# Decode-token attention: score and value matmuls regrouped into stacked 32-row products, with the pacing of that side work and of the first query statistics

A Trainium2 kernel in Tile, reviewed for correctness before it was run.

## The reference

~~~python
import math
import jax, jax.numpy as jnp
from jax import lax
import numpy as np
D_MODEL = 1024
BATCH = 1
SEQ = 1024
DEPTH = 2
DEC_BATCH = 8
DEC_SEQ = 1
PAST_LEN = 1024
PAGE_SIZE = 128
N_MIXERS = 2
N_A = (DEPTH + 1) // 2
N_B = DEPTH // 2
D_RNN = D_MODEL
LRU_BLOCKS = 4
LRU_BW = D_RNN // LRU_BLOCKS
LRU_C = 8.0
CONV_W = 4
N_HEADS = 16
N_KV = 4
GROUP = N_HEADS // N_KV
HEAD_DIM = 64
Q_DIM = N_HEADS * HEAD_DIM
KV_DIM = N_KV * HEAD_DIM
QKV_DIM = Q_DIM + 2 * KV_DIM
WINDOW = 128
BLOCK = WINDOW
D_FF = 4 * D_MODEL
RMS_EPS = 1e-6
NEG_INF = -1e30
kernel_name = "hybrid_rglru_swa_sink_decoder_step"
def rms_norm(x, g):
    xf = x.astype(jnp.float32)
    y = xf * lax.rsqrt(jnp.mean(xf * xf, axis=-1, keepdims=True) + RMS_EPS)
    return (y * g.astype(jnp.float32)).astype(x.dtype)
def causal_conv(x, prev, w, b):
    t = x.shape[1]
    xp = jnp.concatenate([prev.astype(x.dtype), x], axis=1)
    y = xp[:, 0:t] * w[0]
    for k in range(1, CONV_W):
        y = y + xp[:, k:k + t] * w[k]
    return y + b, xp[:, t:]
def rg_lru(x, h0, w_a, b_a, w_x, b_x, lam):
    n, t, _ = x.shape
    f32 = jnp.float32
    xf = x.astype(f32)
    xb = xf.reshape(n, t, LRU_BLOCKS, LRU_BW)
    r = jax.nn.sigmoid(jnp.einsum('ntkb,kbc->ntkc', xb, w_a.astype(f32)).reshape(n, t, D_RNN) + b_a.astype(f32))
    i = jax.nn.sigmoid(jnp.einsum('ntkb,kbc->ntkc', xb, w_x.astype(f32)).reshape(n, t, D_RNN) + b_x.astype(f32))
    log_a = -LRU_C * r * jax.nn.softplus(-lam.astype(f32))
    a = jnp.exp(log_a)
    u = jnp.sqrt(-jnp.expm1(2.0 * log_a)) * (i * xf)
    def step(h, au):
        a_t, u_t = au
        h = a_t * h + u_t
        return h, h
    h_last, hs = lax.scan(step, h0.astype(f32), (a.swapaxes(0, 1), u.swapaxes(0, 1)))
    return hs.swapaxes(0, 1).astype(x.dtype), h_last.astype(h0.dtype)
def recurrent_block(x, h0, conv_prev, w_in, conv_w, conv_b, w_a, b_a, w_x, b_x, lam, w_out):
    u = x @ w_in
    gate, xr = jnp.split(u, 2, axis=-1)
    xc, conv_new = causal_conv(xr, conv_prev, conv_w, conv_b)
    y, h_new = rg_lru(xc, h0, w_a, b_a, w_x, b_x, lam)
    return (y * jax.nn.gelu(gate)) @ w_out, h_new, conv_new
def qkv_heads(x, w_qkv, q_g, k_g):
    n, t, _ = x.shape
    q, k, v = jnp.split(x @ w_qkv, [Q_DIM, Q_DIM + KV_DIM], axis=-1)
    q = rms_norm(q.reshape(n, t, N_KV, GROUP, HEAD_DIM), q_g)
    k = rms_norm(k.reshape(n, t, N_KV, HEAD_DIM), k_g)
    v = v.reshape(n, t, N_KV, HEAD_DIM)
    return q, k, v
def alibi_slopes():
    h = jnp.arange(1, N_HEADS + 1, dtype=jnp.float32)
    return jnp.exp2(-8.0 * h / N_HEADS).reshape(N_KV, GROUP)
def sink_attention(q, k, v, dist, mask, sinks):
    s = jnp.einsum('...qkgd,...skd->...kgqs', q, k).astype(jnp.float32) * (HEAD_DIM ** -0.5)
    s = s - alibi_slopes()[:, :, None, None] * dist.astype(jnp.float32)
    s = jnp.where(mask, s, NEG_INF)
    sink = sinks.astype(jnp.float32).reshape(N_KV, GROUP)[:, :, None, None]
    m = jnp.maximum(jnp.max(s, axis=-1, keepdims=True), sink)
    e = jnp.exp(s - m)
    p = e / (jnp.sum(e, axis=-1, keepdims=True) + jnp.exp(sink - m))
    return jnp.einsum('...kgqs,...skd->...qkgd', p.astype(v.dtype), v)
def swa_prompt(x, w_qkv, q_g, k_g, sinks, w_out, w_buf):
    n, t, _ = x.shape
    nb = t // BLOCK
    q, k, v = qkv_heads(x, w_qkv, q_g, k_g)
    qb = q.reshape(n, nb, BLOCK, N_KV, GROUP, HEAD_DIM)
    def with_prev(z):
        zb = z.reshape(n, nb, BLOCK, N_KV, HEAD_DIM)
        prev = jnp.pad(zb, ((0, 0), (1, 0), (0, 0), (0, 0), (0, 0)))[:, :-1]
        return jnp.concatenate([prev, zb], axis=2)
    qi = jnp.arange(BLOCK)[:, None]
    si = jnp.arange(2 * BLOCK)[None, :]
    dist = qi + BLOCK - si
    key_pos = jnp.arange(nb)[:, None, None] * BLOCK + si[None] - BLOCK
    mask = (dist >= 0) & (dist < WINDOW) & (key_pos >= 0)
    o = sink_attention(qb, with_prev(k), with_prev(v), dist, mask[:, None, None], sinks)
    y = o.reshape(n, t, Q_DIM) @ w_out
    return y, k[:, t - w_buf:], v[:, t - w_buf:]
def swa_sample(x, k_cache, v_cache, w_qkv, q_g, k_g, sinks, w_out):
    n, s, _ = x.shape
    w_buf = k_cache.shape[1]
    q, k, v = qkv_heads(x, w_qkv, q_g, k_g)
    k_all = jnp.concatenate([k_cache.astype(k.dtype), k], axis=1)
    v_all = jnp.concatenate([v_cache.astype(v.dtype), v], axis=1)
    q_pos = PAST_LEN + jnp.arange(s)
    k_pos = jnp.concatenate([PAST_LEN - w_buf + jnp.arange(w_buf), q_pos])
    dist = q_pos[:, None] - k_pos[None, :]
    mask = (dist >= 0) & (dist < WINDOW)
    o = sink_attention(q, k_all, v_all, dist, mask, sinks)
    y = o.reshape(n, s, Q_DIM) @ w_out
    return y, k_all[:, s:], v_all[:, s:]
def sq_relu_mlp(x, w_up, w_down):
    return jnp.square(jax.nn.relu(x @ w_up)) @ w_down
def setup_inputs(seed: int = 0) -> dict:
    key = jax.random.key(seed)
    ks = jax.random.split(key, 24)
    f32 = jnp.float32
    w_buf = min(WINDOW, PAST_LEN)
    def nrm(k, shape, scale):
        return jax.random.normal(k, shape, f32) * scale
    u = jax.random.uniform(ks[15], (N_A, D_RNN), f32, minval=0.9, maxval=0.999)
    a_base = u ** (1.0 / LRU_C)
    lam = jnp.log(a_base) - jnp.log1p(-a_base)
    return {
        "x_prompt": nrm(ks[0], (BATCH, SEQ, D_MODEL), 1.0),
        "x_sample": nrm(ks[1], (DEC_BATCH, DEC_SEQ, D_MODEL), 1.0),
        "state_rglru_h": nrm(ks[2], (N_A, DEC_BATCH, D_RNN), 0.5),
        "state_rglru_conv": nrm(ks[3], (N_A, DEC_BATCH, CONV_W - 1, D_RNN), 1.0),
        "cache_swa_k": nrm(ks[4], (N_B, DEC_BATCH, w_buf, N_KV, HEAD_DIM), 1.0),
        "cache_swa_v": nrm(ks[5], (N_B, DEC_BATCH, w_buf, N_KV, HEAD_DIM), 1.0),
        "norm_mix_g": 1.0 + nrm(ks[6], (DEPTH, D_MODEL), 0.02),
        "norm_mlp_g": 1.0 + nrm(ks[7], (DEPTH, D_MODEL), 0.02),
        "lru_w_in": nrm(ks[8], (N_A, D_MODEL, 2 * D_RNN), D_MODEL ** -0.5),
        "lru_conv_w": nrm(ks[9], (N_A, CONV_W, D_RNN), CONV_W ** -0.5),
        "lru_conv_b": nrm(ks[10], (N_A, D_RNN), 0.01),
        "lru_w_a": nrm(ks[11], (N_A, LRU_BLOCKS, LRU_BW, LRU_BW), LRU_BW ** -0.5),
        "lru_b_a": nrm(ks[12], (N_A, D_RNN), 0.01),
        "lru_w_x": nrm(ks[13], (N_A, LRU_BLOCKS, LRU_BW, LRU_BW), LRU_BW ** -0.5),
        "lru_b_x": nrm(ks[14], (N_A, D_RNN), 0.01),
        "lru_lambda": lam,
        "lru_w_out": nrm(ks[16], (N_A, D_RNN, D_MODEL), D_RNN ** -0.5),
        "attn_w_qkv": nrm(ks[17], (N_B, D_MODEL, QKV_DIM), D_MODEL ** -0.5),
        "attn_q_norm": 1.0 + nrm(ks[18], (N_B, HEAD_DIM), 0.02),
        "attn_k_norm": 1.0 + nrm(ks[19], (N_B, HEAD_DIM), 0.02),
        "attn_sinks": nrm(ks[20], (N_B, N_HEADS), 0.5),
        "attn_w_out": nrm(ks[21], (N_B, Q_DIM, D_MODEL), Q_DIM ** -0.5),
        "mlp_w_up": nrm(ks[22], (DEPTH, D_MODEL, D_FF), D_MODEL ** -0.5),
        "mlp_w_down": nrm(ks[23], (DEPTH, D_FF, D_MODEL), 0.7 * D_FF ** -0.5),
    }
def reference(x_prompt, x_sample, state_rglru_h, state_rglru_conv, cache_swa_k, cache_swa_v,
              norm_mix_g, norm_mlp_g,
              lru_w_in, lru_conv_w, lru_conv_b, lru_w_a, lru_b_a, lru_w_x, lru_b_x, lru_lambda, lru_w_out,
              attn_w_qkv, attn_q_norm, attn_k_norm, attn_sinks, attn_w_out,
              mlp_w_up, mlp_w_down):
    n_p = x_prompt.shape[0]
    w_buf = cache_swa_k.shape[2]
    yp, ys = x_prompt, x_sample
    h_p_list, c_p_list, k_p_list, v_p_list = [], [], [], []
    h_s_list, c_s_list, k_s_list, v_s_list = [], [], [], []
    for layer in range(DEPTH):
        j = layer // N_MIXERS
        hp = rms_norm(yp, norm_mix_g[layer])
        hs = rms_norm(ys, norm_mix_g[layer])
        if layer % N_MIXERS == 0:
            params = (lru_w_in[j], lru_conv_w[j], lru_conv_b[j], lru_w_a[j], lru_b_a[j],
                      lru_w_x[j], lru_b_x[j], lru_lambda[j], lru_w_out[j])
            h0 = jnp.zeros((n_p, D_RNN), state_rglru_h.dtype)
            c0 = jnp.zeros((n_p, CONV_W - 1, D_RNN), hp.dtype)
            mp, h_p, c_p = recurrent_block(hp, h0, c0, *params)
            ms, h_s, c_s = recurrent_block(hs, state_rglru_h[j], state_rglru_conv[j], *params)
            h_p_list.append(h_p); c_p_list.append(c_p)
            h_s_list.append(h_s); c_s_list.append(c_s)
        else:
            mp, k_p, v_p = swa_prompt(hp, attn_w_qkv[j], attn_q_norm[j], attn_k_norm[j],
                                      attn_sinks[j], attn_w_out[j], w_buf)
            ms, k_s, v_s = swa_sample(hs, cache_swa_k[j], cache_swa_v[j], attn_w_qkv[j], attn_q_norm[j],
                                      attn_k_norm[j], attn_sinks[j], attn_w_out[j])
            k_p_list.append(k_p); v_p_list.append(v_p)
            k_s_list.append(k_s); v_s_list.append(v_s)
        yp = yp + mp
        ys = ys + ms
        yp = yp + sq_relu_mlp(rms_norm(yp, norm_mlp_g[layer]), mlp_w_up[layer], mlp_w_down[layer])
        ys = ys + sq_relu_mlp(rms_norm(ys, norm_mlp_g[layer]), mlp_w_up[layer], mlp_w_down[layer])
    return (yp, ys,
            jnp.stack(h_p_list), jnp.stack(c_p_list), jnp.stack(k_p_list), jnp.stack(v_p_list),
            jnp.stack(h_s_list), jnp.stack(c_s_list), jnp.stack(k_s_list), jnp.stack(v_s_list))
_drawn_inputs = setup_inputs
def setup_inputs(seed=0):
    import zlib
    import numpy as np
    out = dict(_drawn_inputs(seed))
    spreads = {}
    factors = {'norm_mlp_g': 2.911,
     'lru_b_a': 25.613,
     'lru_b_x': 8.0,
     'attn_q_norm': 45.392,
     'attn_k_norm': 7.856,
     'attn_sinks': 200.0}
    for name, (base, spread) in spreads.items():
        noise = np.random.default_rng([zlib.crc32(name.encode()), seed]).standard_normal(out[name].shape)
        drawn = base * np.exp(spread * noise) if base else spread * noise
        out[name] = __import__('jax').numpy.asarray(drawn.astype(out[name].dtype))
    for name, factor in factors.items():
        out[name] = (out[name] * factor).astype(out[name].dtype)
    return out
~~~

## The kernel before

This version passed the check below.

Parts that the change does not touch are left out, as marked.

~~~python
import math
from contextlib import ExitStack
import numpy as np
import concourse.bass as bass
import concourse.tile as tile
from concourse import mybir
from concourse._compat import with_exitstack
F32 = mybir.dt.float32
F32R = mybir.dt.float32r
AF = mybir.ActivationFunctionType
ALU = mybir.AluOpType
PSUM = bass.MemoryType.PSUM
P = 128
D = 1024
M8 = D // P
SEQ = 1024
NS = 8
T = SEQ + NS
CH = T // 3
NCH = 3
DFF = 4096
NB = SEQ // P
HALF = T // 2
NCK = 5
NSP = [14, 15]
CHUNKS = [[range(3 * c, min(3 * c + 3, 14)) for c in range(NCK)],
          [[14, 0, 1]] + [range(3 * c - 1, 3 * c + 2) for c in range(1, NCK)]]
KEPT = [None, 14]
RQ = 2 * P * 3
QT = T // 4
KCOLS = [slice(c * CH, (c + 1) * CH) for c in range(NCH)]
QCOLS = [slice(0, 3 * P), slice(3 * P, 6 * P), slice(6 * P, T)]
NPAIR = DFF // (2 * P)
EPS = 1e-6
MASKED = 256.0 * 1e30
SLOPES = [2.0 ** (-8.0 * (h + 1) / 16.0) for h in range(16)]
HEAD_PERM = [((2 * (t // 4) + u) * 4 + t % 4) for t in range(8) for u in range(2)]
VEC = {}
# ... lines 39 to 47 left out
NVEC = _off
C_DIST, C_ID, C_BLK = 0, 256, 384
NCONST = 512
LRU = [(s[0], int(s[1])) for s in (
    "c1 c0 x4 g0 c2 c3 r0 c4 x5 s0 g1 c5 r1 x7 x6 s1 g2 r2 s2 c7 o5 c6 o0 o1 o3 g3 r3 s3 o6 o2 o4 o7").split()]
@with_exitstack
def trunk(ctx: ExitStack, tc: tile.TileContext, I, O):
    nc = tc.nc
    pe, act, dve, pool, sp = nc.tensor, nc.scalar, nc.vector, nc.gpsimd, nc.sync
    cp = ctx.enter_context(tc.tile_pool(name="cp", bufs=1))
    ap = ctx.enter_context(tc.tile_pool(name="ap", bufs=33))
    wp = ctx.enter_context(tc.tile_pool(name="wp", bufs=12))
    rp = ctx.enter_context(tc.tile_pool(name="rp", bufs=2))
# ... lines 61 to 65 left out
    def swap_banks(name):
        open_banks.close()
        psum["pool"] = open_banks.enter_context(tc.tile_pool(name=name, bufs=8, space=PSUM, reuse_waits="tile"))
    swap_banks("p0")
    def swap_small(name, bufs, width=CH):
# ... lines 71 to 73 left out
        small["pool"] = open_small.enter_context(tc.tile_pool(name=name, bufs=bufs, reuse_waits="tile"))
# ... lines 75 to 79 left out
    def A(s="a"):
        return ap.tile([P, T], F32, tag="A", name=nm(s))
    def W(s="w"):
        return wp.tile([P, T], F32, tag="W", name=nm(s))
    def S(s="s", n=CH):
        t = small["pool"].tile([P, small["width"]], F32, tag="S", name=nm(s))
        return t if n == small["width"] else t[:, :n]
    BANKS = {"N": 1, "P": 3, "S": 2, "T": 1, "O": 1}
    ring = ["P", "P", "P", "S", "S", "T", "O"]
    turn = [0]
    def B(tag=None):
# ... lines 91 to 93 left out
        return psum["pool"].tile([P, 512], F32, tag=tag, bufs=BANKS[tag], name=nm("b" + tag))
    def DB(tag):
        return psum["pool"].tile([P, 1024], F32, tag="D" + tag, bufs=2 if tag == "G" else 1, name=nm("bD"))
# ... lines 97 to 104 left out
    con = cp.tile([P, NCONST], F32, name="con")
    ones = cp.tile([P, P], F32, name="ones")
    pool.memset(ones, 1.0 / D)
    vec = cp.tile([P, NVEC], F32, name="vec")
    aux = cp.tile([P, CH], F32, name="aux")
# ... lines 110 to 121 left out
    def fetch(n):
        while len(raws) < min(n, len(units)):
# ... lines 124 to 127 left out
            if not direct:
                raws.append(small["pool"].tile([P, RQ], F32, tag="Q", name=nm("raw")))
            elif name[:2] == "ds" and j >= 2:
                raws.append(A("raw"))
            else:
                raws.append(rp.tile([P, D], F32, tag="R", name=nm("raw")))
# ... lines 134 to 149 left out
    loaded = {}
    def add_units(name, src, n, alloc=lambda j: W):
        for j in range(n):
            units.append((name, j, src[j], alloc(j)))
# ... lines 154 to 189 left out
    def passes(w, x):
        (wh, wl), (xh, xl) = w, x
        return ((wh, xh), (wh, xl), (wl, xh))
    def mm_steps(outs, w, xs, chunks, col=lambda k: k * P, ks=None):
        nk = len(xs)
        for k in ks or range(nk):
# ... lines 196 to 268 left out
    def pin_tables():
        tc.keep_in_program_order(act.preload_act_table_set("natural_log_exp_and_others"))
    def down_steps(w, srcs, xs, gname, hs, before=None, after=None, col=lambda m, k: k * P, early=0):
        for c in range(NCH):
            ssq = SumSq() if gname else None
# ... lines 274 to 330 left out
    def out_proj(name, srcs, xsrc, gname, r, spill, **kw):
        xs, ws = [], []
        def grow(n):
            while len(xs) < n:
                xs.append(A("x"))
                sp.dma_start(xs[-1], xsrc[len(xs) - 1])
        def need(n, x=True):
            while len(ws) < n:
                ws.append(unit(name, len(ws), 0))
# ... lines 340 to 387 left out
    BY = {1: ("A11", "B11"), 2: ("A12", "B21"), 3: ("S4", "B22"), 4: ("A22", "T4"),
          5: ("S1", "T1"), 6: ("S2", "T2"), 7: ("S3", "T3")}
    LOOK = 4
    ORDER = (1, 2, 6, 7, 5, 4, 3)
    FINAL = (1, 2, 6, 7, 5, 3, 4)
    LASTS = (("up", NPAIR - 1), ("dn", 4 * NCK - 1))
    SOON = (8, 9, 10, 11, 12, 13, 15)
    PROG = [("up", q, i) for q in (0, 1) for i in (1, 2)] + [("up", q, i) for i in (3, 7, 6, 5, 4) for q in (0, 1)]
    PROG += [("up", q, i) for q in range(2, NPAIR) for i in (FINAL if ("up", q) in LASTS else ORDER)]
    NUP = len(PROG)
    PROG += [("dn", b, i) for b in range(4 * NCK) for i in (FINAL if ("dn", b) in LASTS else ORDER)]
    SUMS = {"S1": ("A21", "A22", ALU.add), "S2": ("S1", "A11", ALU.subtract),
# ... lines 400 to 469 left out
    PLACE = {n: slice(k * HALF, (k + 1) * HALF) for k, n in enumerate(("B11", "T3", "B21", "B22", "T1", "T2", "T4"))}
# ... lines 471 to 488 left out
    def sums_of(e, o, to):
        t = small["pool"].tile([P, T], F32, tag="U", name=nm("ts"))
# ... lines 491 to 503 left out
    def sums_kept(e, o, ops):
        t = small["pool"].tile([P, T], F32, tag="U", name=nm("ts"))
# ... lines 506 to 523 left out
    def mlp_products(layer, tok, pw, r, spill, acc, gnext, after):
# ... lines 525 to 534 left out
        for n, (kind, q, i) in enumerate(PROG):
# ... lines 536 to 555 left out
            d = z["g"] if i in (1, 5, 6) else z[7] if i == 4 else z.get(i, z["g"])
            with ExitStack() as s:
                if final and i != 1:
                    s.enter_context(tc.issue_after(last["product"]))
                last["product"] = product(d, alone, wt, (tok if up else ahead).ops[x] if up else ahead.ops[q // 4][x])
            e, o, g = z["e"], z["o"], inner(z["g"])
            e0, e1, o0, o1 = [quarters(t[:, h]) for t in (e, o) for h in (H0, H1)]
            if i in (1, 6, 5) or i == 3:
                t, f = {1: (e0, g), 6: (o0, g), 5: (o1, g), 3: (e1, inner(d))}[i]
                with tc.high_priority():
                    last["copy"] = act.copy(t, f).ins
            if i == 2:
                dve.tensor_tensor(e0, inner(d), e0, ALU.add)
# ... lines 569 to 572 left out
            elif i == 4:
                dve.tensor_tensor(o0, inner(d), o0, ALU.add)
            ready = {4: "o", 3: "" if alone and not final else "e", 5: "e" if 3 in z else ""}.get(i, "")
            if ready and up:
                t = z[ready]
# ... lines 578 to 588 left out
            if i == (4 if 3 in z else 3):
                if up and q == KEPT[layer]:
                    stores.append(sums_kept(e, o, ahead.ops[0]))
                elif up and q < nsp:
                    stores.append(sums_of(e, o, hsum[layer][q]))
                del st[q]
            pw.look(n)
            for g in stores:
                next(g, None)
            if up and q == NPAIR - 1:
                k = ORDER.index(i)
                ahead.fetch(0, (3 if KEPT[layer] is None else 2) * (k + 1), n)
                ahead.split(n)
            elif not up:
                c, k = q // 4, 7 * (q % 4) + ORDER.index(i)
                ahead.split(n)
                if c + 1 < NCK:
                    ahead.fetch(c + 1, 8 * k // 20 if k <= 20 else 8 + 3 * (k - 20), n)
                else:
                    if k < rest:
                        raw.append(last_tile(k))
                    if k in (11, 15, 19, 23) and raw:
                        with tc.issue_after(last["copy"]):
                            hs.append(op_at(*raw.pop(0)))
        swap_banks(f"pd{layer}")
        swap_small(f"s{layer + 1}", *((9,) if layer else (8, QCOLS[0].stop)))
        ws = [unit(f"ds{layer}", j, min(2, rest - 1 - j)) for j in range(rest)]
        hn = [(A("hh"), A("hl")) for _ in range(M8)] if gnext else None
        run(down_steps(lambda m: ws, hs, xs, gnext, hn, after=after, col=lambda m, k: m * P))
        return hn
    def attention(hs):
        qg = cp.tile([P, 1], F32, name="qg")
        kg = cp.tile([P, 1], F32, name="kg")
        nsink = cp.tile([P, 16], F32, name="nsink")
        nsink_row = cp.tile([P, 1], F32, name="nsink_row")
        dve.tensor_scalar(qg, V("qg"), 0.0625, None, ALU.mult)
        dve.tensor_scalar(kg, V("kg"), -0.5, None, ALU.mult)
        dve.tensor_scalar(nsink, VV("sinks"), -1.0, None, ALU.mult)
        dve.tensor_scalar(nsink_row, V("sink_row"), -1.0, None, ALU.mult)
        qrow = aux[:, 0:P]
        qblk = qrow.rearrange("p (n t u i) -> p n t u i", n=NS, t=2, u=2)
        pool.memset(qrow, 0.0)
        ks = aux[:, P:P + 2 * NS].rearrange("p (t n) -> p t n", t=2)
        den = [cp.tile([P, 4], F32, name=f"den{i}") for i in range(4)]
        fac = [cp.tile([P, 6 * NB], F32, name=f"fac{i}") for i in range(3)]
        halves = blk[:, 0:P:P // 2]
        def take_out(o):
            s, x = S("sq"), S("x")
            act.activation(s, o, AF.Square)
            act.copy(x, o)
            return s, x
        def qk_norm(sx, gcol):
            s, x = sx
            st = B("N")[:, :CH]
            pe.matmul(st, lhsT=blk, rhs=s, start=True, stop=True)
            r = rstd_m2(st)
            dve.scalar_tensor_tensor(x, x, gcol, r, ALU.mult, ALU.mult)
            return x
# ... lines 647 to 649 left out
        def parts(x):
# ... lines 651 to 653 left out
            return hi, x
        def factors_of(y, x, st, q):
            act.activation(q, st, AF.Ln, bias=eps)
            act.activation(y, q, AF.Exp, scale=-0.5)
            act.activation(q, y, AF.Square)
            dve.scalar_tensor_tensor(q, st, eps, q, ALU.add, ALU.mult)
            dve.scalar_tensor_tensor(y, q, -3.0, y, ALU.add, ALU.mult)
            dve.scalar_tensor_tensor(x, st, eps, y, ALU.add, ALU.mult)
        def q_take(t, c, ps):
            p, i = divmod(t, 4)
            sl = QCOLS[c]
            n = sl.stop - sl.start
            if c == 0:
                qs[t] = (A("q0"), A("q1"))
            s, hi, lo = S("sq", n), S("hi", n), S("lo", n)
            act.activation(s, ps, AF.Square)
            act.activation(r_(hi), ps, AF.Identity, scale=qg[:, 0:1])
            dve.scalar_tensor_tensor(r_(lo), ps, qg[:, 0:1], hi, ALU.mult, ALU.subtract)
            if c == 2:
                for u in range(2):
                    h = slice(64 * u, 64 * u + 64)
                    dve.tensor_copy(qblk[h, :, p, u, i], ps[h, SEQ - sl.start:T - sl.start])
            for u, (own, other) in enumerate(((lower, upper), (upper, lower))):
                sp.dma_start(qs[t][u][own, sl], hi[own, :])
                sp.dma_start(qs[t][u][other, sl], lo[own, :])
            return s
        stq = {}
        def q_stats(t, c, s):
            stq.setdefault(t, []).append(s)
            if c < 2:
                return
            st, ss, chain = B("N"), stq.pop(t), None
            for b in (6, 7, 0, 1, 2, 3, 4, 5):
                r, j = divmod(b, 4)
                with ExitStack() as x:
                    if chain:
                        x.enter_context(tc.issue_after(chain))
                    chain = pe.matmul(st[32 * j:32 * j + 32, r * P:r * P + P], lhsT=blk[:, 0:P:4], rhs=ss[b // 3][:, b % 3 * P:b % 3 * P + P],
                                      start=True, stop=True).ins
            sb = S("sts", 256)
            act.copy(sb, st[:, 0:256])
            def rest():
                for r in range(2):
                    pe.transpose(st[:, 256 + r * P:256 + r * P + P], sb[:, r * P:r * P + P], ident)
                sums = st[:, 256:512].rearrange("p (b x) -> p b x", x=32)[:, :, 0:32:16]
                y, x, q = (fac[t % 3][:, 2 * NB * k:2 * NB * k + 2 * NB].rearrange("p (b u) -> p b u", u=2) for k in range(3))
                factors_of(y, x, sums, q)
# ... lines 701 to 704 left out
        def q_evac(t, c, ps):
# ... lines 706 to 708 left out
            else:
                stats0.append(lambda: stats0.append(q_stats(t, c, s)))
        def k_evac(p, c, sx):
            if c == 0:
                kst[p] = [(A("kh"), A("kl")) for _ in range(2)]
            k = qk_norm(sx, kg[:, 0:1])
            if c == 2:
# ... lines 716 to 719 left out
                pool.tensor_copy(ks[:, p, :], k[:, SEQ - o:T - o])
            for n, x in enumerate(parts(k)):
                for u, own in enumerate((lower, upper)):
                    for half in (lower, upper):
                        sp.dma_start(kst[p][u][n][half, cs(c)], x[own, :])
        done = {("q", 0), ("k", 0)}
        def proj_steps(tag, w, cols, take, evac):
            ps = [B("P")[:, :sl.stop - sl.start] for sl in cols]
            for k in range(M8):
                for a, (wt, xt) in enumerate(passes(w, hs[k])):
                    for c, sl in enumerate(cols):
                        pe.matmul(ps[c], lhsT=r_(wt[:, k * P:k * P + P]), rhs=r_(xt[:, sl]),
                                  start=(k == 0 and a == 0), stop=(k == M8 - 1 and a == 2))
                    yield
            sx = [take(c, o) for c, o in enumerate(ps)]
            yield
            for c in range(NCH):
                evac(c, sx[c])
                yield
            done.add(tag)
        v_tiles = [(W("vh"), W("vl")) for _ in range(2)]
        vnew = tc.dram_tile([2, D], F32, name="vnew")
        def vblk(b, p):
            return [x[:, b * P:b * P + P] for x in v_tiles[p]]
        def v_proj():
            w = [unit("v", 0, 1), unit("v", 1, 1)]
            def mms(o, sl):
                n = 0
                for k in range(M8):
                    wh, wl = w[k // 4]
                    xh, xl = hs[k]
                    ws = slice((k % 4) * 256, (k % 4) * 256 + 256)
                    for xt, wt in ((xh, wh), (xh, wl), (xl, wh)):
                        pe.matmul(o, lhsT=r_(xt[:, sl]), rhs=r_(wt[:, ws]), start=(n == 0), stop=(n == 3 * M8 - 1))
                        n += 1
            for b2 in range(NB // 2):
                ps = B("S")
                for j in range(2):
                    b = 2 * b2 + j
                    mms(ps[:, j * 256:j * 256 + 256], slice(b * P, b * P + P))
                for p in range(2):
                    hi, lo = [x[:, 2 * b2 * P:2 * b2 * P + 2 * P].rearrange("p (b d) -> p b d", b=2) for x in v_tiles[p]]
                    v = ps.rearrange("p (b q d) -> p b q d", b=2, q=2)[:, :, p, :]
                    act.copy(r_(hi), v)
                    dve.tensor_tensor(r_(lo), v, hi, ALU.subtract)
                if b2 in (1, 2):
                    stats0.pop()()
                if b2 == 3:
                    vo = S("vo")
                    act.copy(vo[:, :256], ps[:, 256:512])
                    sp.dma_start(O["v"], vo[:, :256])
            ps = B("T")
            mms(ps[:NS, :256], slice(SEQ, T))
            vo = S("vo")
            act.copy(vo[:NS, :256], ps[:NS, :256])
            sp.dma_start(vnew.rearrange("h (n j) -> (h n) j", n=4), vo[:NS, :256])
        bias2 = A("bias")
        ses = [W("se"), W("se")]
        ses = [x[:, h * 514:h * 514 + 514].rearrange("p (u k) -> p u k", u=2) for x in ses for h in range(2)]
        outs = {}
        ohl = {}
        srcs = [None] * M8
        STEPS = [(t, b) for t in range(8) for b in range(NB)]
        WAVE = [(k, m) for k in range(4) for m in range(3)] + [(0, 3)]
        WAVE += [(4, 0), (4, 1), (4, 2), (1, 3), (5, 0), (5, 1), (5, 2), (2, 3), (3, 3), (4, 3), (5, 3)] + [(6, m) for m in range(4)]
        osm = aux[:, 2 * P:2 * P + 8 * NS].rearrange("p (t n) -> p t n", t=8)
        live = {}
        def heads(t):
            p, i = divmod(t, 4)
            return [(2 * p + u) * 4 + i for u in range(2)]
        def stage_a(j):
            t, b = STEPS[j]
            p, i = divmod(t, 4)
            se, dn, s = ses[j % 4], den[j % 4], B("S")
            hd = heads(t)
            k0 = max(b - 1, 0) * P
            n = P if b == 0 else 2 * P
            f = fac[t % 3]
            for u in range(2):
                o = (j % 2) * 512 + u * 256
                pool.tensor_scalar(bias2[:, o + 256 - n:o + 256], distM[:, 256 - n:256], f[:, 2 * NB + 2 * b + u:2 * NB + 2 * b + u + 1],
                                   0.25 * SLOPES[hd[u]], ALU.mult, ALU.mult)
            pool.tensor_copy(se[:, :, 256], nsink[:, hd[0]:hd[1] + 1:4])
            for u in range(2):
                for a, y in enumerate(kst[p][u]):
                    pe.matmul(s[:, u * 256:u * 256 + 256], lhsT=r_(qs[t][u][:, b * P:b * P + P]), rhs=r_(y[:, k0:k0 + 256]),
                              start=(a == 0), stop=(a == 1))
            for u in range(2):
                o = (j % 2) * 512 + u * 256 + 256
                dve.tensor_tensor_reduce(
                    se[:, u, 256 - n:256], s[:, u * 256:u * 256 + n], bias2[:, o - n:o],
                    scale=f[:, 2 * b + u:2 * b + u + 1], scalar=nsink[:, hd[u]:hd[u] + 1], op0=ALU.add, op1=ALU.min, accum_out=dn[:, u:u + 1])
                act.activation(se[:, u, 256 - n:257], se[:, u, 256 - n:257], AF.Exp, scale=-1.0,
                               bias=dn[:, u:u + 1], accum_out=dn[:, 2 + u:3 + u])
            dve.reciprocal(dn[:, 2:4], dn[:, 2:4])
# ... lines 815 to 817 left out
        def stage_b(j):
# ... lines 819 to 821 left out
            for h in range(first, 2):
                for u in range(2):
                    pe.transpose(pt[:, h * 256 + u * P:h * 256 + u * P + P], se[:, u, h * P:h * P + P], ident)
            pw = W("pt")
            hi, lo = pw[:, 0:512], pw[:, 512:1024]
# ... lines 827 to 830 left out
        def stage_c(j):
# ... lines 832 to 839 left out
            op = live["o"]
            hi, lo = live.pop(("pt", j))
            first = 1 if b == 0 else 0
            o = op[:, (b % 2) * 256:(b % 2) * 256 + 256]
            n = 0
            for h in range(first, 2):
                vh, vl = vblk(b - 1 + h, p)
                d = slice(h * 256, h * 256 + 256)
                for x, y in ((vh, hi), (vh, lo), (vl, hi)):
                    pe.matmul(o, lhsT=r_(x), rhs=r_(y[:, d]), start=(n == 0), stop=(n == 3 * (2 - first) - 1))
                    n += 1
            if b % 2 == 1:
                dst = slice((b - 1) * P, (b + 1) * P)
                for u in range(2):
                    h = slice(64 * u, 64 * u + 64)
                    src = op[h, :].rearrange("p (b u q) -> p b u q", b=2, u=2)[:, :, u, :]
                    d = [x[h, dst].rearrange("p (b q) -> p b q", b=2) for x in ((outs[t],) if t < 6 else ohl[t])]
                    if t < 6:
                        (dve.tensor_copy if u else act.copy)(d[0], src)
                    else:
                        last["o"] = act.copy(r_(d[0]), src).ins
                        dve.tensor_tensor(r_(d[1]), src, d[0], ALU.subtract)
        kc, vc, zs = [], [], []
        def load_cache():
            z = S("z")
            sp.dma_start(z[:, 129:257], I["dist_s"])
            zs.append(z)
            for p in range(2):
                kt = A("kc")
                kv = kt[:, :D].rearrange("p (n j) -> p n j", n=NS)
                sp.dma_start(kv[:, :, 0:127], I["k_cache"][p])
                dve.tensor_copy(kv[:, :, 127], ks[:, p, :])
                sp.dma_start(O["ks"][p], kt[:, :D])
                kc.append(kv)
            for h in range(2):
                vt = A("vc")
                vv = vt[:, :D].rearrange("p (n j) -> p n j", n=4)
                for part in (slice(0, 112), slice(112, 127)):
                    sp.dma_start(vv[part], I["v_cache"][part, 4 * h:4 * h + 4, :])
                sp.dma_start(vt[127:128, :D], vnew[h:h + 1, :])
                sp.dma_start(O["vs"][h], vt[:, :D])
                vc.append(vv)
        def samples():
            sq, qn = S("sq"), S("qn")
            dve.tensor_tensor(sq[:, :P], qrow, qrow, ALU.mult)
            dve.tensor_scalar(qn[:, :P], qrow, qg[:, 0:1], None, ALU.mult)
            qblk = qn[:, :P].rearrange("p (n t u i) -> p n t u i", n=NS, t=2, u=2)
            dd = cp.tile([P, 5], F32, name="dd")
            st = B("N")
            for u in range(2):
                pe.matmul(st[:, P:P + 1], lhsT=sq[:, :P], rhs=halves[:, u:u + 1], start=u == 0, stop=u == 1)
            factors_of(dd[:, 2:3], dd[:, 3:4], st[:, P:P + 1], dd[:, 4:5])
            dve.tensor_scalar(dd[:, 3:4], dd[:, 3:4], -0.25, None, ALU.mult)
            for n in range(NS):
                for p in range(2):
                    o = n * 16 + p * 8
                    last["smp"] = pe.matmul(st[:, o:o + 8], lhsT=kc[p][:, n, :], rhs=qblk[:, n, p, :, :].rearrange("p u i -> p (u i)"),
                                            start=True, stop=True).ins
                    yield
            last.pop("smp")
            sb = S("ssb")
            dve.tensor_copy(sb[:, :P], st[:, :P])
            st2 = B("N")
            pe.transpose(st2[:, :P], sb[:, :P], ident)
            z = zs[0]
            dve.tensor_scalar(z[:, 129:257], z[:, 129:257], V("slope_row"), dd[:, 3:4], ALU.mult, ALU.mult)
            dve.tensor_copy(z[:, 128:129], nsink_row)
            dve.tensor_tensor_reduce(z[:, 0:P], st2[:, :P], z[:, 129:257], scale=dd[:, 2:3], scalar=nsink_row[:, 0:1],
                                     op0=ALU.add, op1=ALU.min, accum_out=dd[:, 0:1])
            e = S("e")
            act.activation(e[:, 0:P + 1], z[:, 0:P + 1], AF.Exp, scale=-1.0, bias=dd[:, 0:1], accum_out=dd[:, 1:2])
            dve.reciprocal(dd[:, 1:2], dd[:, 1:2])
            dve.tensor_scalar(e[:, 0:P], e[:, 0:P], dd[:, 1:2], None, ALU.mult)
            st3 = B("N")
            pe.transpose(st3[:, :P], e[:, :P], ident)
            dve.tensor_copy(sb[:, P:2 * P], st3[:, :P])
            yield from range(8)
            st4 = B("N")
            for n in range(NS):
                for p in range(2):
                    o = n * 16 + p * 8
                    pe.matmul(st4[:, o:o + 8], lhsT=vc[n // 4][:, n % 4, p * P:p * P + P], rhs=sb[:, P + o:P + o + 8],
                              start=True, stop=True)
                    yield
                    yield
            dve.tensor_copy(sb[:, :P], st4[:, :P])
            sv = sb[:, :P].rearrange("p (n q u i) -> p n q u i", n=NS, q=2, u=2)
            for t in range(8):
                p, i = divmod(t, 4)
                for u in range(2):
                    h = slice(64 * u, 64 * u + 64)
                    dve.tensor_copy(osm[h, t, :], sv[h, :, p, u, i])
        with tc.issue_after(last["copy"]):
            wk, wq = unit("k", 0, 1), unit("q", 0, 1)
        proj_many([wk, wq], hs, lambda i, c, o: q_evac(0, c, o) if i else k_evac(0, c, take_out(o)), (KCOLS, QCOLS))
        v_proj()
        def filler():
            for t in range(1, 8):
                if t == 4:
                    yield from proj_steps(("k", 1), unit("k", 1, 1), KCOLS, lambda c, o: take_out(o), lambda *a: k_evac(1, *a))
                yield from proj_steps(("q", t), unit("q", t, 1 if t < 7 else 0), QCOLS, lambda *a, t=t: q_take(t, *a),
                                      lambda *a, t=t: q_stats(t, *a))
        def split_o(t, sl):
            if t not in ohl:
                srcs[t] = ohl[t] = (A("oh"), A("ol"))
            split_act_dve(ohl[t][0], ohl[t][1], outs[t][:, sl], sl)
        def between(m, c):
            if c < 0 or (m, c) == (4, 0):
                need(m + 1, False)
            if m > 4 and c == 0:
                need(min(m + 2, M8))
            if (m, c) == (6, 0):
                load_cache()
            if (m, c) == (0, 1):
                side.append(samples())
            if (m, c) == (0, 2):
                for t in range(8):
                    split_act_dve(ohl[t][0], ohl[t][1], osm[:, t, :], slice(SEQ, T))
        side = []
        fill = filler()
        def take(n):
            for _ in range(n):
                next(fill, None)
        NJ = 8 * NB
        WHEN = (44, 47, 49, 54, 60)
        AHEAD, T0, T1, TF, J0, JS = 2, 24, 7, 3.6, 52, 46
        take(T0)
        for j in range(AHEAD):
            stage_a(j)
            take(T1)
        for j in range(NJ):
            if j + AHEAD < NJ:
                while ("q", STEPS[j + AHEAD][0]) not in done:
                    take(1)
                stage_a(j + AHEAD)
            if j == J0:
                run(fill)
                xs, need, grow, fill = out_proj("wo1", srcs, spill, "g_mlp1", None, spill1, before=between, after=ahead(1), early=WAVE)
            if JS <= j < JS + 6:
                split_o(j - JS, cs(0))
            if j in WHEN:
                ensure(index["wo1", WHEN.index(j)])
            if j == J0 + 5:
                grow(2)
            if J0 + 4 <= j < J0 + 7:
                split_o(j - J0 - 4, slice(CH, SEQ))
            n = int((j + 1) * TF) - int(j * TF) if j < J0 else 3 if j < J0 + 8 else 4
            take(n // 2)
            stage_b(j)
            if j < J0 + 8:
                take(n - n // 2)
            stage_c(j - 1) if j > 0 else None
            if j >= J0 + 8:
                take(n - n // 2)
        take(4)
        stage_c(NJ - 1)
        for t in range(3, 6):
            with tc.issue_after(last["o"]):
                split_o(t, slice(CH, SEQ))
        more = True
        while more:
            with ExitStack() as s:
                if "smp" in last:
                    s.enter_context(tc.issue_after(last["smp"]))
                more = next(fill, fill) is not fill
            with tc.issue_after(last["mm"]):
                for s in side:
                    next(s, None)
        return xs
    warm, wo = S("warm"), B("N")
    pool.memset(warm[:, :P], 1.0)
    for _ in range(9):
        pe.matmul(wo[:, :P], lhsT=warm[:, :P], rhs=warm[:, :P], start=True, stop=True)
    xs = [A("x") for _ in range(M8)]
    raws += [A("raw") for _ in range(2)]
    order = {}
    def queue(eng, op, *a, **kw):
        with ExitStack() as s:
            if eng in order:
                s.enter_context(tc.issue_after(order[eng]))
            order[eng] = op(*a, **kw).ins
    def put_x(eng, ms, c):
        for m in ms:
            queue(eng, eng.dma_start, xs[m][:, cs(c)], I["xT"][m][:, cs(c)])
    def put_w(q):
        queue(sp, sp.dma_start, raws[q // 2][:, 512 * (q % 2):512 * (q % 2) + 512], I["w_first"][q])
    put_x(act, (1, 2, 3), 0)
    put_x(sp, (0,), 0)
    put_w(0)
    put_w(1)
    put_x(sp, (4,), 0)
    put_w(2)
    put_w(3)
    with tc.issue_after(order[sp]):
        fetch(4)
    for c in (1, 2):
        put_x(sp, range(M8), c)
    order.pop(act)
    pin_tables()
    act.copy(r_(ones), ones)
    hs = [(A("hh"), A("hl")) for _ in range(M8)]
    gw = 4 * M8
    dve.tensor_scalar(vec[:, :gw], vec[:, :gw], -0.5, None, ALU.mult)
    sp8 = cp.tile([P, M8], F32, name="sp8")
    nsp8 = cp.tile([P, M8], F32, name="nsp8")
    soft = S("soft")
    lam, with_e, with_z = VV("lam"), soft[:, 0:M8], soft[:, M8:2 * M8]
    act.activation(with_e, lam, AF.Abs)
    act.activation(with_e, with_e, AF.Exp, scale=-1.0)
    order[pool] = pool.tensor_scalar(with_z, with_e, 1.0, 2.0, ALU.mult, ALU.add).ins
    put_x(pool, (5, 6, 7), 0)
    dve.reciprocal(with_z, with_z)
    with tc.issue_after(order[pool]):
        pool.tensor_tensor(with_z, with_z, with_e, ALU.mult)
    pool.tensor_tensor(with_e, with_z, with_z, ALU.mult)
# ... lines 1055 to 1064 left out
    def tokens(c, ms):
        for m in ms:
            x, (hi, lo), g = xs[m][:, cs(c)], hs[m], V("g_mix0", m)
            queue(act, act.activation, r_(hi[:, cs(c)]), x, AF.Copy, scale=g)
            queue(dve, dve.scalar_tensor_tensor, r_(lo[:, cs(c)]), x, g, hi[:, cs(c)], ALU.mult, ALU.subtract)
    def squares(c):
        ssq = SumSq()
        with tc.issue_after(order[act]), tc.issue_after(order[dve]):
            for m in range(M8):
                sq, add = ssq.add(xs[m][:, cs(c)], m)
                order[act], order[dve] = sq, add or order[dve]
        return ssq
    def factor(ssq, c):
        with tc.issue_after(last["mm"]):
            token_factors(ssq, rx[:, cs(c)])
    queue(sp, sp.dma_start, con, I["con"])
    cst = cp.tile([P, M8, 3, NS], F32, name="cst")
    pre = aux[:, 2 * P:2 * P + M8 * NS].rearrange("p (m n) -> p m n", m=M8)
    tap = S("tap")[:, :M8 * NS].rearrange("p (m n) -> p m n", m=M8)
    queue(sp, sp.dma_start, cst, I["conv_state"])
    h0 = cp.tile([P, M8, NS], F32, name="h0")
    queue(sp, sp.dma_start, h0, I["h_state"])
    sp.dma_start(O["conv"][:, :, 3:19].rearrange("p m (k n) -> p m k n", k=2), cst[:, :, 1:3, :])
    for k in range(3):
        wk = VV(f"cw{k}").unsqueeze(2).broadcast_to([P, M8, NS])
        pool.tensor_tensor(tap if k else pre, cst[:, :, k, :], wk, ALU.mult)
        if k:
# ... lines 1092 to 1095 left out
    IN_W = (2, 3, 5, 6, 7)
    def conv_evac(m, c, o):
        if c == 0:
            xrc[m] = (A("xr"), (W if m in IN_W else A)("xc"))
        xr, xc = xrc[m]
        with tc.high_priority():
            last["xr", m] = dve.tensor_tensor(xr[:, cs(c)], o, rx[:, cs(c)], ALU.mult).ins
        act.activation(xc[:, cs(c)], xr[:, cs(c)], AF.Identity, scale=V("cw3", m), bias=V("cb", m))
    def conv(m):
        xr, xc = xrc.pop(m)
        with tc.issue_after(last["xr", m if m < 6 else 6]):
            for d, w in ((1, "cw2"), (2, "cw1"), (3, "cw0")):
                dve.scalar_tensor_tensor(xc[:, d:SEQ], xr[:, 0:SEQ - d], V(w, m), xc[:, d:SEQ], ALU.mult, ALU.add)
# ... lines 1109 to 1118 left out
    def xr_first():
        wf = [tuple(W("w") for _ in range(2)) for _ in range(2)]
        first = [wf[k // 4] for k in range(M8)]
        at = [lambda k, u=u: k // 2 % 2 * 512 + u * 256 + k % 2 * P for u in range(2)]
        ws = [first, first]
        nloaded[0] = 2
        pair = [B()[:, :CH] for _ in range(2)]
        for q in range(4):
# ... lines 1127 to 1132 left out
            for k in (2 * q, 2 * q + 1):
                for u in range(2):
                    mm_group([pair[u]], first, hs, [0], ks=(k,), col=at[u])
        with tc.issue_after(order[act]), tc.issue_after(order[dve]):
            ws += [unit("in", 8 + m, 3 - m) for m in (2, 3)]
        tokens(1, range(M8))
# ... lines 1139 to 1144 left out
        def group(m, c, ssq=None):
            o = B()[:, :CH]
            for k, _ in enumerate(mm_steps([o], ws[m], hs, [c], **({"col": at[m]} if m < 2 else {}))):
                if k == 3 and ssq:
                    ready[0] += 1
# ... lines 1150 to 1152 left out
            flush()
        with tc.issue_after(last["mm"]):
            group(2, 0)
        group(3, 0)
# ... lines 1157 to 1169 left out
    def gates(kb):
        w = unit("gate", kb, 3)
        xk = [xcs.pop(2 * kb), xcs.pop(2 * kb + 1)]
        for mm in range(2):
            for g, b in ((1, "bx"), (0, "ba")):
                ri = A("ri")
                for c, o in proj(w, xk, col=lambda k: k * 512 + g * 256 + mm * P):
                    with tc.high_priority():
                        last["gate"] = act.activation(ri[:, cs(c)], o, AF.Sigmoid, bias=V(b, 2 * kb + mm)).ins
                if g:
                    dve.tensor_tensor(ri, ri, ys[2 * kb + mm], ALU.mult)
                rr[2 * kb + mm, g] = ri
    def recur(kb):
        ms = (2 * kb, 2 * kb + 1)
        for m in ms:
            act.activation(ys[m], rr[m, 0], AF.Tanh, scale=sp8[:, m:m + 1])
        with tc.issue_after(last["gate"]):
            for m in ms:
                act.activation(rr[m, 0], rr[m, 0], AF.Exp, scale=nsp8[:, m:m + 1])
        for m in ms:
            r, t = rr[m, 0], ys[m]
# ... lines 1191 to 1196 left out
    def scans(kb):
        for m in (2 * kb, 2 * kb + 1):
            r, i, t = rr.pop((m, 0)), rr.pop((m, 1)), ys[m]
            with tc.issue_after(last["xr", 6 if kb else 5]):
                dve.tensor_tensor(i, t, i, ALU.mult)
            dve.tensor_tensor_scan(t[:, :SEQ], r[:, :SEQ], i[:, :SEQ], 0.0, ALU.mult, ALU.add)
# ... lines 1203 to 1206 left out
    def gate_out(m):
        y = ys.pop(m)
        for c, o in proj(unit("in", m, 3 if ("o", m) != LRU[-1] else 0), hs):
            g = S("g")
# ... lines 1211 to 1245 left out
_OUT_SHAPES = {
# ... lines 1247 to 1281 left out
def _layout(a):
# ... lines 1283 to 1313 left out
    put("qg", np.tile(f("attn_q_norm")[0], 2)[:, None])
    put("kg", np.tile(f("attn_k_norm")[0], 2)[:, None])
# ... lines 1316 to 1329 left out
def _build(arrays):
    import concourse.bacc as bacc
    nc = bacc.Bacc("TRN2", target_bir_lowering=False, num_devices=1)
    I = {n: nc.dram_tensor(n, a.shape, mybir.dt.from_np(a.dtype), kind="ExternalInput").ap() for n, a in arrays.items()}
    O = {n: nc.dram_tensor("o_" + n, s, F32, kind="ExternalOutput").ap() for n, s in _OUT_SHAPES.items()}
# ... lines 1335 to 1358 left out
~~~

## The change

The decode samples used 32 narrow matmuls, with each cache block loaded as weights for only eight moving columns. The new form makes the small query or probability block the weights, zero-padded to 32 columns. It streams the cache block and accumulates four blocks into each 32-partition strip of one bank. Scores therefore come out with one row per (sample, head), which removes the score transpose; the value result is transposed once at the end. The side work needs fewer steps, the explicit ordering of filler matmuls behind sample matmuls is dropped, and the first query statistics move one block later in `v_proj`.

~~~diff
--- before.py
+++ after.py
@@ -761,9 +761,9 @@
                     hi, lo = [x[:, 2 * b2 * P:2 * b2 * P + 2 * P].rearrange("p (b d) -> p b d", b=2) for x in v_tiles[p]]
                     v = ps.rearrange("p (b q d) -> p b q d", b=2, q=2)[:, :, p, :]
                     act.copy(r_(hi), v)
                     dve.tensor_tensor(r_(lo), v, hi, ALU.subtract)
-                if b2 in (1, 2):
+                if b2 > 1:
                     stats0.pop()()
                 if b2 == 3:
                     vo = S("vo")
                     act.copy(vo[:, :256], ps[:, 256:512])
@@ -879,57 +879,60 @@
                 sp.dma_start(vt[127:128, :D], vnew[h:h + 1, :])
                 sp.dma_start(O["vs"][h], vt[:, :D])
                 vc.append(vv)
         def samples():
-            sq, qn = S("sq"), S("qn")
+            sq = S("sq")
+            pads = [S("qn") for _ in range(2)]
+            slots = [x[:, 24:280].rearrange("p (k y) -> p k y", y=32)[:, :, 0:8] for x in pads]
+            for x in pads:
+                pool.memset(x[:, 0:280], 0.0)
             dve.tensor_tensor(sq[:, :P], qrow, qrow, ALU.mult)
-            dve.tensor_scalar(qn[:, :P], qrow, qg[:, 0:1], None, ALU.mult)
-            qblk = qn[:, :P].rearrange("p (n t u i) -> p n t u i", n=NS, t=2, u=2)
+            for g, x in enumerate(slots):
+                dve.tensor_scalar(x, qrow[:, g * 64:g * 64 + 64].rearrange("p (k e) -> p k e", e=8), qg[:, 0:1], None, ALU.mult)
             dd = cp.tile([P, 5], F32, name="dd")
             st = B("N")
             for u in range(2):
                 pe.matmul(st[:, P:P + 1], lhsT=sq[:, :P], rhs=halves[:, u:u + 1], start=u == 0, stop=u == 1)
             factors_of(dd[:, 2:3], dd[:, 3:4], st[:, P:P + 1], dd[:, 4:5])
             dve.tensor_scalar(dd[:, 3:4], dd[:, 3:4], -0.25, None, ALU.mult)
-            for n in range(NS):
-                for p in range(2):
-                    o = n * 16 + p * 8
-                    last["smp"] = pe.matmul(st[:, o:o + 8], lhsT=kc[p][:, n, :], rhs=qblk[:, n, p, :, :].rearrange("p u i -> p (u i)"),
-                                            start=True, stop=True).ins
-                    yield
-            last.pop("smp")
-            sb = S("ssb")
-            dve.tensor_copy(sb[:, :P], st[:, :P])
-            st2 = B("N")
-            pe.transpose(st2[:, :P], sb[:, :P], ident)
+            def stacked(o, moving):
+                chain = last["mm"]
+                for s in range(4):
+                    for j in range(4):
+                        k = 4 * j + s
+                        at = 24 + 32 * (k % 8) - 8 * s
+                        with tc.issue_after(chain):
+                            chain = pe.matmul(o[32 * j:32 * j + 32, :P], lhsT=pads[k // 8][:, at:at + 32], rhs=moving(*divmod(k, 2)),
+                                              start=s == 0, stop=s == 3).ins
+            yield from range(12)
+            stacked(st, lambda n, p: kc[p][:, n, :])
             z = zs[0]
             dve.tensor_scalar(z[:, 129:257], z[:, 129:257], V("slope_row"), dd[:, 3:4], ALU.mult, ALU.mult)
             dve.tensor_copy(z[:, 128:129], nsink_row)
-            dve.tensor_tensor_reduce(z[:, 0:P], st2[:, :P], z[:, 129:257], scale=dd[:, 2:3], scalar=nsink_row[:, 0:1],
+            yield
+            dve.tensor_tensor_reduce(z[:, 0:P], st[:, :P], z[:, 129:257], scale=dd[:, 2:3], scalar=nsink_row[:, 0:1],
                                      op0=ALU.add, op1=ALU.min, accum_out=dd[:, 0:1])
             e = S("e")
             act.activation(e[:, 0:P + 1], z[:, 0:P + 1], AF.Exp, scale=-1.0, bias=dd[:, 0:1], accum_out=dd[:, 1:2])
             dve.reciprocal(dd[:, 1:2], dd[:, 1:2])
             dve.tensor_scalar(e[:, 0:P], e[:, 0:P], dd[:, 1:2], None, ALU.mult)
+            yield from range(8)
             st3 = B("N")
             pe.transpose(st3[:, :P], e[:, :P], ident)
-            dve.tensor_copy(sb[:, P:2 * P], st3[:, :P])
-            yield from range(8)
+            for g, x in enumerate(slots):
+                dve.tensor_copy(x, st3[:, g * 64:g * 64 + 64].rearrange("p (k e) -> p k e", e=8))
+            yield from range(6)
             st4 = B("N")
-            for n in range(NS):
-                for p in range(2):
-                    o = n * 16 + p * 8
-                    pe.matmul(st4[:, o:o + 8], lhsT=vc[n // 4][:, n % 4, p * P:p * P + P], rhs=sb[:, P + o:P + o + 8],
-                              start=True, stop=True)
-                    yield
-                    yield
+            stacked(st4, lambda n, p: vc[n // 4][:, n % 4, p * P:p * P + P])
+            sb = S("ssb")
             dve.tensor_copy(sb[:, :P], st4[:, :P])
-            sv = sb[:, :P].rearrange("p (n q u i) -> p n q u i", n=NS, q=2, u=2)
-            for t in range(8):
-                p, i = divmod(t, 4)
+            yield from range(6)
+            pe.transpose(st4[:, P:2 * P], sb[:, :P], ident)
+            sv = st4[:, P:2 * P].rearrange("p (n q u i) -> p n q u i", n=NS, q=2, u=2)
+            for p in range(2):
                 for u in range(2):
                     h = slice(64 * u, 64 * u + 64)
-                    dve.tensor_copy(osm[h, t, :], sv[h, :, p, u, i])
+                    dve.tensor_copy(osm[h, 4 * p:4 * p + 4, :], sv[h, :, p, u, :].rearrange("p n i -> p i n"))
         with tc.issue_after(last["copy"]):
             wk, wq = unit("k", 0, 1), unit("q", 0, 1)
         proj_many([wk, wq], hs, lambda i, c, o: q_evac(0, c, o) if i else k_evac(0, c, take_out(o)), (KCOLS, QCOLS))
         v_proj()
@@ -995,14 +998,9 @@
         stage_c(NJ - 1)
         for t in range(3, 6):
             with tc.issue_after(last["o"]):
                 split_o(t, slice(CH, SEQ))
-        more = True
-        while more:
-            with ExitStack() as s:
-                if "smp" in last:
-                    s.enter_context(tc.issue_after(last["smp"]))
-                more = next(fill, fill) is not fill
+        for n, _ in enumerate(fill):
             with tc.issue_after(last["mm"]):
                 for s in side:
                     next(s, None)
         return xs
~~~

## The check

The check is the build for the chip, then a run in the instruction-level simulator with its race detector on. The run must end, and the outputs must be finite and agree with the reference within bounds. The ways it can end:

A. it passes
B. a data race: two accesses to the same memory (SBUF, PSUM or DRAM) that nothing orders, a PSUM bank conflict among them
C. a semaphore race: a wait that different increments can meet, or an increment or clear that is not ordered with a wait and can change what the wait sees
D. deadlock or hang: instructions wait on each other for ever, whether the build finds the cycle, the simulator stops, or the run times out
E. NaN or inf turns up in an output or on the way
F. wrong values: finite, but they differ from the reference by more than the check allows
G. a read of memory that was never written or still holds another tile's data, or an access out of bounds
H. the build refuses the kernel: no space, an operand or instruction that the hardware rules do not allow, or a check of the builder such as low-precision accumulation
I. the chip stops the program with an error

## The review, before the run

**Padded windows.** Slots lie at columns 24+32k' to 24+32k'+8 of each pad. The window starts at `at = 24 + 32 * (k % 8) - 8 * s`, so its slot sits at offset 8s.
- At s=3 the previous slot ends exactly where the window begins. At s=0 the next slot starts exactly where the window ends. No foreign slot leaks in.
- The largest window is 248..280, inside `pool.memset(x[:, 0:280], 0.0)`. The smallest starts at 24. No unwritten byte is read.

**Row layout.** Output row 32j+8s+e equals 8k+e with k=4j+s=2n+p, which is n*16+p*8+u*4+i. That is the order of `qrow`, of `st[:, P:P+1]`, of `slope_row` and of the former `st2`. `moving(*divmod(k, 2))` gives (n, p), matching `kc[p][:, n, :]` and `vc[n // 4][:, n % 4, ...]`.

**Value side.** `st4` holds rows (n,p,u,i) by value columns. The transpose into `st4[:, P:2*P]` restores the former `sb` layout. `osm[h, 4*p:4*p+4, :]` takes [64, i, n] from the permuted source, so t=4p+i as before.

**PSUM groups.** Four groups are open together in one bank, one per 32-partition quadrant, and each starts at s=0. The Trainium skill's PSUM page says a start clears written-bits per bank and per written quadrant, so these groups are independent. Strip j=1 cannot clear strip j=0, and s=1..3 add zeros outside their own eight rows. A model that cleared the whole bank would lose sums, but nothing shown suggests one. fp32 matmuls with 32 output rows at 32j already run in `q_stats`.

**Column P of `st`.** The starts clear its bits, not its data. `factors_of` reads it earlier in program order, and same-bank tracking keeps that order. The transpose into `st4` depends on `sb`, which depends on the copy of `st4[:, :P]`.

**Pads used twice.** The score matmuls read the pads, DVE overwrites the slots from `st3`, and the value matmuls read them again. These are tracked RAW and WAR edges on one tile. The zero columns are never rewritten.

**Pacing against `between(0, 2)`.** It reads `osm`, so `samples()` must be exhausted first. The old generator yielded 16+8+32=56 times. The new one yields 12+1+8+6+6=33, so 34 calls finish it, inside a span that already held 57. The `for` loop gives side work one call fewer at the very end, which is harmless.

**Bank N, one buffer.** Old holds were about steps 1–17 and 25–57. New ones are 1–14, step 22 alone, and 28–34. Only step 22 is outside the old spans, and `st3` is written and read there in one step. A filler use of N meets no longer hold than before.

**S slots, eight.** This place deserves the least trust, because `SumSq` and `token_factors` are not shown.
- The two pads live from step 1 to 28, `z` to 14, and `e` from 14 to 22, so up to four are held at the `z`/`e` handover, plus a short-lived `sq`.
- Formerly `qn` and `z` were held, and later `sb`.
- From its use in `squares`, `ssq.add` looks like one accumulator plus a temporary. Even two accumulators and two temporaries fit beside four.

**Order edges.** `chain` starts from `last["mm"]` and then follows program order, so it cannot form a cycle by itself. The outer `issue_after(last["mm"])` may repeat the first edge; a repeated ordering edge should be harmless. No shown line still reads `last["smp"]`.

**`stats0`.** `b2 > 1` fires at b2=2 and b2=3. That is still two pops: the first runs `q_stats` and pushes `rest`, the second runs `rest`. No other N bank is taken between them. Three square tiles live one block longer while `v_proj` takes no S tile. `fac[0]` is still written before `stage_a(0)`.

**Numerics and operands.** Products stay fp32 over the same 128-deep contraction, and the added terms are exact zeros. `kc` and `vc` are fully written, key 127 included. Each DVE instruction has at most one PSUM tensor input.

Chances: A 82%, B 2%, C 1%, D 6%, E 1%, F 4%, G 1%, H 3%, I 0%.

Forecast: A

## The result

The version passed the check. It also gave the right result on a Trainium2 chip.

## Why

The version passed, so each risky place held in this run. No run with a part left out is shown, so the slips below are reasoned and not run.

**The shifted windows.** `at = 24 + 32 * (k % 8) - 8 * s` with `k = 4 * j + s` gives only eight starts in a pad: 24, 48, 72, 96, 152, 176, 200 and 224. Slots are 8 columns wide and 32 apart, and the wanted slot sits at offset 8s in its window.

The preceding slot ends at offset 8s - 24, which is 0 at s=3. The next slot begins at offset 8s + 32, which is 32 at s=0. Both just miss the window. With slots 24 apart, the preceding slot would fall at offsets 0 to 8 for s=3 and add a wrong block into the rows of s=0.

Every window ends by column 256, inside `pool.memset(x[:, 0:280], 0.0)`. Without that memset the matmuls would read gap columns that these tiles never wrote.

**Accumulation in one bank.** `start=s == 0, stop=s == 3` opens one group per value of j, and all four are open at once. Each writes its own `o[32 * j:32 * j + 32, :P]`, which is exactly one quadrant. The Trainium skill's PSUM page says that a start clears the written-bits of the bank only in the quadrants the matmul writes, so one strip cannot undo another.

Later blocks add exact zeros outside their own eight rows. On the chip, a start on every matmul would have left real sums only in the rows of s=3 and zeros in the other 24.

**Row order.** Output row 32j + 8s + e is 8k + e, and `moving(*divmod(k, 2))` makes k = 2n + p. That is the order of `qrow`, so `slope_row`, `dd` and `nsink_row` still meet the right rows without the old transpose. The final transpose brings `st4` back to value columns on partitions, and `rearrange("p n i -> p i n")` matches `osm[h, 4 * p:4 * p + 4, :]`.

**Reuse of the pads and banks.** The score matmuls read the slots, the copies from `st3` overwrite them, and the value matmuls read them again. These accesses are on the same tiles in code order, so Tile orders them. Column P of `st` is read by `factors_of` before the score groups start. `sb` is copied out of `st4[:, :P]` before the transpose that reads `sb` writes `st4[:, P:2 * P]`.

**Pacing.** `between(0, 2)` reads `osm` after `between(0, 1)` has appended `samples()`. The old generator needed 57 calls in that span and passed. The new one has 12 + 1 + 8 + 6 + 6 = 33 yields and ends on its 34th call. Had it grown past the span, the split would have been coded before the write of `osm`.

**First query statistics.** `b2 > 1` is true for b2 = 2 and 3, so there are still two pops: the first runs `q_stats` and pushes `rest`, the second runs `rest`. A third pop would have met an empty list, and a single pop would have left `fac[0]` unwritten.

**What is not settled.** `SumSq`, `token_factors` and `out_proj` are partly left out. The printed lines therefore do not fully show how the eight S slots and the single N bank are shared between samples and filler. The build and the run show that this schedule fits, but not by what margin. Whether the dropped `last["smp"]` edge or the later pops gained time is not shown.

## On a chip

A simulator pass leaves open whether silicon clears and keeps written-bits per quadrant as this code needs; the PSUM page reports that rule as measured on trn2, and says a breach gives wrong numbers with no error. The same page says that engines meeting in one bank and quadrant raise a collision, which depends on timing. The right result reported from a Trainium2 chip is evidence on both for that run, and nothing shown speaks of repeated runs.

## The review in hindsight

The forecast of A was right. Two steps decided it: the window check ("No foreign slot leaks in") and the reading of the four open groups as one per quadrant ("Strip j=1 cannot clear strip j=0"). Together they closed the two ways in which finite wrong values were most likely.

One number is wrong. The review says "The largest window is 248..280". That takes k % 8 = 7 together with s = 0, but s is k % 4, so k % 8 = 7 comes only with s = 3 and the window is 224..256. Column 280 is the end of the slice from which the slots are viewed, not of any matmul operand. The slip was on the safe side, and the conclusion that no unwritten byte is read stands.

The S-slot count was rightly marked as least certain. The pool at that point is opened with `(8, QCOLS[0].stop)`, so eight slots was correct, but the demand of the filler rests on lines that are left out. The pacing argument was sound because it compared call counts with a version that had passed.

## What to carry to other kernels

When several small operands are packed into one padded tile and read through sliding windows, list every window start that the loop can produce and compare both edges with the neighbouring slots and with the cleared range. When several accumulation groups that each begin with a start are open in one PSUM bank on trn2, check that each covers its own 32-partition quadrants, since a start clears written-bits by bank and quadrant. When side work is paced by yields, recount the calls against the first reader of its result.
